# A change to a kernel

A Trainium2 kernel in raw Bass. Each change is traced through the code before it is run; then its result is given, and at the end why.

## The inputs

From the reference program:

~~~python
D_MODEL = 1024
BATCH = 1
SEQ = 512
DEPTH = 1
DEC_BATCH = 8
DEC_SEQ = 16
PAST_LEN = 1024
CHUNK = 64
CONV_W = 4
LRU_WIDTH = 1024
LRU_HEADS = 8
LRU_BLOCK = LRU_WIDTH // LRU_HEADS
LRU_C = 8.0
D_INNER = 2 * D_MODEL
SSD_HEAD_DIM = 64
SSD_HEADS = D_INNER // SSD_HEAD_DIM
SSD_GROUPS = 4
HEADS_PER_GROUP = SSD_HEADS // SSD_GROUPS
D_STATE = 128
SSD_CONV_DIM = D_INNER + 2 * SSD_GROUPS * D_STATE
N_BRANCH = 2
FFN_DIM = 2816
EPS = 1e-6
IN_COLS = 2 * LRU_WIDTH + D_INNER + SSD_CONV_DIM + SSD_HEADS + N_BRANCH * D_MODEL
kernel_name = 'hybrid_rglru_ssd_macaron_stream_step'
~~~

The reference program's inputs, by name, type and shape:

~~~text
x_prompt: float32 [1, 512, 1024]
x_sample: float32 [8, 16, 1024]
state_lru_conv: float32 [1, 8, 3, 1024]
state_lru_h: float32 [1, 8, 1024]
state_ssd_conv: float32 [1, 8, 3, 3072]
state_ssd_h: float32 [1, 8, 32, 64, 128]
norm_ffn1_g: float32 [1, 1024]
ffn1_w_up: float32 [1, 1024, 5632]
ffn1_w_down: float32 [1, 2816, 1024]
norm_mix_g: float32 [1, 1024]
w_in: float32 [1, 1024, 9248]
b_gate: float32 [1, 2048]
lru_conv_w: float32 [1, 4, 1024]
lru_conv_b: float32 [1, 1024]
lru_w_rg: float32 [1, 8, 128, 128]
lru_b_rg: float32 [1, 1024]
lru_w_ig: float32 [1, 8, 128, 128]
lru_b_ig: float32 [1, 1024]
lru_lambda: float32 [1, 1024]
ssd_conv_w: float32 [1, 4, 3072]
ssd_conv_b: float32 [1, 3072]
ssd_dt_bias: float32 [1, 32]
ssd_A_log: float32 [1, 32]
ssd_D: float32 [1, 32]
ssd_norm_g: float32 [1, 2048]
w_br_lru: float32 [1, 1024, 1024]
w_br_ssd: float32 [1, 2048, 1024]
w_out: float32 [1, 1024, 1024]
norm_ffn2_g: float32 [1, 1024]
ffn2_w_up: float32 [1, 1024, 5632]
ffn2_w_down: float32 [1, 2816, 1024]
norm_final_g: float32 [1024]
~~~

## The kernel

This version passes the check below. Parts that the changes do not touch are left out, as marked.

~~~python
from contextlib import ExitStack
import concourse.bass as bass
from concourse import mybir
F32 = mybir.dt.float32
F32R = mybir.dt.float32r
ACT = mybir.ActivationFunctionType
ALU = mybir.AluOpType
P = 128
D_MODEL = 1024
SEQ, DEC_B, DEC_L = 512, 8, 16
TOK = SEQ + DEC_B * DEC_L
HALF = TOK // 2
KT = D_MODEL // P
NT = TOK // P
# ... lines 15 to 17 left out
GROUPS, HPG = 4, 8
PAIRS = HPG // 2
D_INNER = 2048
CONV_TILES = KT + 24
COL_GATE, COL_Z, COL_XBC, COL_DT, COL_MIX = 1024, 2048, 4096, 7168, 7200
HIST = 3
EXT_P = HIST + SEQ
EXT = EXT_P + DEC_B * (HIST + DEC_L)
TAIL = HIST * (1 + DEC_B)
# ... lines 27 to 29 left out
UP_UNITS = [2 * n for n in FFN_GROUPS]
FFN_UNITS = sum(UP_UNITS) + 8 * len(FFN_GROUPS)
PRE_OUTS = 2 + 2 * NT
# ... lines 33 to 42 stand in the diff
U_END, O_FIN = U_FFN2 + FFN_UNITS, O_FFN2 + FFN_UNITS
V_SCW, V_SCB, V_LCB = 0, 96, 120
V_LCW, V_BR, V_BI, V_LAM, V_NF1, V_NMIX, V_NF2, V_SNG, V_BG = (128 + x for x in (0, 32, 40, 48, 56, 64, 72, 80, 96))
V_SET1 = 112
def norm_index(kind):
    return {"ffn1": 0, "mix": 1, "grp": 2, "ffn2": 2 + GROUPS}[kind]
SQ_FFN1, SQ_MIX, SQ_GRP, SQ_FFN2 = 0, KT, 2 * KT, 2 * KT + GROUPS * PAIRS
# ... lines 50 to 59 left out
DT_V, DT_A = 16, 8
N_PARAMS, N_CONST = 17, 18
SEMAPHORES = """const xin0 xin1 xin2 xin3 xin4 params w_in0 w_in1 w_hi_done w_lo_done out_ready out_free
# ... lines 63 to 69 stand in the diff
def halves(ap):
    return ap.rearrange("p (h c) -> p h c", h=2)
def sampled(ap):
    return ap.rearrange("p (b c) -> p b c", b=DEC_B)
def layer(nc, x_prompt, x_sample, state_lru_conv, state_lru_h, state_ssd_conv, state_ssd_h,
# ... lines 75 to 77 left out
          w_br_lru, w_br_ssd, w_out, norm_ffn2_g, ffn2_w_up, ffn2_w_down, norm_final_g,
# ... lines 79 to 81 left out
    with ctx:
        def sb(stack, name, shape, dt=F32):
            return stack.enter_context(nc.sbuf_tensor(name, shape, dt))
        s = {n: ctx.enter_context(nc.semaphore(n)) for n in SEMAPHORES}
        resid = sb(ctx, "resid", [P, KT, TOK])
        act_hi = sb(ctx, "act_hi", [P, KT, TOK], F32R)
        act_lo = sb(ctx, "act_lo", [P, KT, TOK], F32R)
# ... lines 89 to 108 left out
        rtmp = sb(ctx, "rtmp", [P, TOK])
# ... lines 110 to 116 left out
        with ExitStack() as sc:
            h_hi = sb(sc, "h_hi", [P, 8, TOK], F32R)
            h_lo = sb(sc, "h_lo", [P, 8, TOK], F32R)
            ff_t = sb(sc, "ff_t", [P, TOK])
            ff_a = sb(sc, "ff_a", [P, TOK])
            ff_h = sb(sc, "ff_h", [P, TOK])
            tail_rows = sb(sc, "tail_rows", [TAIL, CONV_TILES * P])
            htail_rows = sb(sc, "htail_rows", [1 + DEC_B, D_MODEL])
            g_fin = sb(sc, "g_fin", [P, D_MODEL])
            y_out = sb(sc, "y_out", [P, 2, D_MODEL])
            fin = sb(sc, "fin", [P, 8, NT])
        y_sq = squares[:, :, 0:512]
        mix = ExitStack()
        acc_ssd = sb(mix, "acc_ssd", [P, KT, TOK])
# ... lines 131 to 137 stand in the diff
        with ExitStack() as sc:
            w_gates = sb(sc, "w_gates", [P, 2, P])
            xc, t_r, t_i, l_a, l_t2, l_a2, l_u, g_2, g_q, g_t, h_seq = (
                sb(sc, n, [P, TOK]) for n in
# ... lines 142 to 156 left out
        xf = sb(mix, "xf", [P, PAIRS + 2, TOK])
        sz = sb(mix, "sz", [P, PAIRS, TOK])
# ... lines 159 to 173 left out
        with ExitStack() as sc:
            yn_hi = sb(sc, "yn_hi", [P, PAIRS, TOK], F32R)
            yn_lo = sb(sc, "yn_lo", [P, PAIRS, TOK], F32R)
        mix.close()
        pu = [ctx.enter_context(nc.psum_tensor(f"pu{i}", [P, 2, 512], F32)) for i in range(2)]
# ... lines 179 to 184 stand in the diff
            return pu[o % 2][:, :, 0:HALF]
        FFNS = ((U_FFN1, O_FFN1, 0, ffn1_w_up[0], ffn1_w_down[0]),
                (U_FFN2, O_FFN2, 22, ffn2_w_up[0], ffn2_w_down[0]))
        W_IN = w_in[0]
# ... lines 189 to 191 left out
        def ffn_plan(u, o, ci):
            for gi, n in enumerate(FFN_GROUPS):
# ... lines 194 to 197 left out
        def _(sp):
            def load(k, base, per, i, src, nk=KT, wide=False):
                side = (base + k) % 2
                if not (isinstance(i, int) and base + per * i + k < 2):
                    sp.wait_ge(s["w_lo_done"], per * i + (base + k - 1))
                dst = w_raw[:, side, 0:nk, :]
                if wide:
                    dst = w_raw[:, side, :, :].rearrange("p (k two) c -> p k (two c)", two=2)
                sp.dma_start(dst, src).then_inc(s[f"w_in{side}"], 16)
            def cols(w, c, k0=0, nk=KT, width=P):
                return w[k0 * P:(k0 + nk) * P, bass.ds(c, width)].rearrange("(k p) c -> p k c", p=P)
            def load_ffn(u, o, ci, w_up, w_down, first):
                tile0 = 0
                for gi, n, uu, _, _, ud, _ in ffn_plan(u, o, ci):
# ... lines 212 to 219 left out
                    with sp.Fori(0, KT // 2) as i:
                        for k in range(2):
                            load(k, ud, 2, i, cols(w_down, i * (2 * P) + k * P, tile0, n), n)
                    tile0 += n
            for t in range(NT):
                src = x_prompt[0, t * P:(t + 1) * P, :] if t < NT - 1 else x_sample.rearrange("b l d -> (b l) d")
                sp.dma_start(x_rows[:, t, :], src).then_inc(s[f"xin{t}"], 16)
            load_ffn(*FFNS[0], True)
            with sp.Fori(0, KT) as j:
                for k in range(2):
                    load(k, U_LRU, 2, j, cols(W_IN, j * P + k * COL_GATE))
            load(0, U_DT, 1, 0, cols(W_IN, COL_DT))
            with sp.Fori(0, GROUPS) as g:
                for k in range(PAIRS):
                    load(k, U_GRP, GRP_UNITS, g, cols(W_IN, g * 512 + (COL_XBC + k * P)))
# ... lines 235 to 249 stand in the diff
            load_ffn(*FFNS[1], False)
            for t in range(NT):
                sp.wait_ge(s["out_free"], O_FIN + t + 1)
                dst = y_prompt[0, t * P:(t + 1) * P, :] if t < NT - 1 else y_sample.rearrange("b l d -> (b l) d")
                sp.dma_start(dst, y_out[:, t % 2, :]).then_inc(s["y_dma"], 16)
                if t < NT - 1:
                    sp.wait_ge(s["y_dma"], 16 * (t + 1))
            sp.wait_ge(s["y_dma"], 16 * NT)
        @block.gpsimd
        def _(pool):
# ... lines 260 to 287 left out
            pool.wait_ge(s["out_free"], O_LRU)
            pool.dma_start(x_spill, resid[:, :, :].rearrange("p k t -> p (k t)")).then_inc(s["spill"], 16)
            pool.memset(ext[:, 0:HIST], 0.0).then_inc(s["hist_in"], 1)
            pool.memset(acc_ssd[:, 0, :], 0.0).then_inc(s["htail_in"], 1)
            pool.memset(acc_ssd[:, 1:KT, :], 0.0).then_inc(s["acc_zero"], 1)
            def history(n, c):
                pool.wait_ge(s["conv"], n * 7 + 1)
                dst = ext[:, EXT_P:EXT].rearrange("p (b c) -> p b c", b=DEC_B)[:, :, 0:HIST]
                src = hist[:, bass.ds(c, 1), :].rearrange("p o (b w) -> p (o b) w", b=DEC_B)
                pool.tensor_copy(dst, src).then_inc(s["hist_in"], 1)
            def last_rows(n, c):
                pool.wait_ge(s["ext_in"], n * 3 + 3)
                dst = tail[:, bass.ds(c, 1), :].rearrange("p o w -> p (o w)")
                pool.tensor_copy(dst[:, 0:HIST], ext[:, SEQ:EXT_P]).then_inc(s["tail_in"], 1)
                src = ext[:, EXT_P:EXT].rearrange("p (b c) -> p b c", b=DEC_B)[:, :, DEC_L:DEC_L + HIST]
                pool.tensor_copy(dst[:, HIST:TAIL].rearrange("p (b w) -> p b w", b=DEC_B), src).then_inc(s["tail_in"], 1)
                pool.wait_ge(s["tail_in"], n * 2 + 2)
            with pool.Fori(0, KT) as j:
                pool.wait_ge(s["gates_mm"], j + 1)
                pool.dma_start(w_gates[:, 0, :], lru_w_rg[0, bass.ds(j, 1)].rearrange("o i j -> i (o j)")).then_inc(s["wg_in"], 16)
                pool.dma_start(w_gates[:, 1, :], lru_w_ig[0, bass.ds(j, 1)].rearrange("o i j -> i (o j)")).then_inc(s["wg_in"], 16)
# ... lines 309 to 313 left out
                pool.tensor_copy(dst[:, 1:1 + DEC_B], h_seq[:, SEQ + DEC_L - 1:TOK:DEC_L]).then_inc(s["htail_in"], 1)
# ... lines 315 to 318 left out
            with pool.Fori(0, GROUPS) as g:
                pool.wait_ge(s["out_free"], g * GRP_OUTS + O_GRP)
                pool.dma_start(e_g[:, :], e_spill[bass.ds(g * HPG, HPG), :]).then_inc(s["eg_in"], 16)
                with nc.allow_non_contiguous_dma(reason="one number per head"):
                    pool.dma_start(d_g[:, :], ssd_D[0, bass.ds(g * HPG, HPG)].rearrange("(h o) -> h o", o=1)).then_inc(s["eg_in"], 16)
                pool.memset(ht[:, :, :], 0.0).then_inc(s["ht_zero"], 1)
                def load_state(qq):
                    for a in range(2):
                        pool.dma_start(h0[:, a, :, :], h_src[bass.ds(g * PAIRS + (2 * qq + a), 1)].rearrange(
                            "o r b n -> r (o b) n")).then_inc(s["h0_in"], 16)
# ... lines 329 to 334 left out
                for t in range(NT):
# ... lines 336 to 338 left out
                    for part, dst in ((da_hr, m_hi), (da_lo, m_lo)):
                        col = part[:, t, bass.ds(g * HPG, HPG)]
                        if part is da_hr:
                            col = col.bitcast(F32)
                        pool.tensor_tensor(dst[:, :, :], col.unsqueeze(2).to_broadcast([P, HPG, P]), le,
# ... lines 344 to 347 left out
                                   ALU.mult).then_inc(s["bseq"], 1)
                pool.wait_ge(s["hs_out"], g * 64 + 32)
# ... lines 350 to 355 stand in the diff
            pool.dma_start(lru_conv_p[0, 0], tail_rows[0:HIST, 0:D_MODEL]).then_inc(s["tails_out"], 16)
            pool.dma_start(ssd_conv_p[0, 0], tail_rows[0:HIST, D_MODEL:]).then_inc(s["tails_out"], 16)
            pool.dma_start(lru_conv_s[0].rearrange("b w c -> (b w) c"), tail_rows[HIST:TAIL, 0:D_MODEL]).then_inc(s["tails_out"], 16)
            pool.dma_start(ssd_conv_s[0].rearrange("b w c -> (b w) c"), tail_rows[HIST:TAIL, D_MODEL:]).then_inc(s["tails_out"], 16)
            pool.dma_start(lru_h_p[0], htail_rows[0:1, :]).then_inc(s["tails_out"], 16)
            pool.dma_start(lru_h_s[0], htail_rows[1:1 + DEC_B, :]).then_inc(s["tails_out"], 16)
            pool.dma_start(g_fin[:, :], norm_final_g.rearrange("(o d) -> o d", o=1).to_broadcast([P, D_MODEL])).then_inc(s["gfin"], 16)
# ... lines 363 to 365 left out
        def _(pe):
            def open_out(o):
                if not (isinstance(o, int) and o < 2):
                    pe.wait_ge(s["out_free"], o - 1)
            def products(dst, side, tiles, hi, lo, ready=None):
                n, at, ins = 3 * len(tiles), 0, None
                for k, c in tiles:
                    if ready:
                        ready(k)
                    for w, a in ((w_hi, hi), (w_hi, lo), (w_lo, hi)):
                        for h in range(2):
                            ins = pe.matmul(dst[:, h, :], w[:, side, c, :], a[:, k, h * HALF:(h + 1) * HALF],
                                            start=(at == 0), stop=(at == n - 1))
                        at += 1
                ins.then_inc(s["out_ready"], 1)
            def unit(ub, ob, per_u, per_o, i, hi, lo, nk=KT, ready=None):
                pe.wait_ge(s["w_lo_done"], i * per_u + (ub + 1))
                open_out(i * per_o + ob)
                products(out(ob), ub % 2, [(t, t) for t in range(nk)], hi, lo, ready)
# ... lines 385 to 392 left out
            def ffn(u, o, ci, sq0):
                norm_sum(sq0, KT)
                def cut(k):
                    pe.wait_ge(s["xl_done"], sq0 + (k + 1))
                for gi, n, uu, ou, cc, ud, od in ffn_plan(u, o, ci):
                    with pe.Fori(0, n) as i:
                        for k in range(2):
                            unit(uu + k, ou + k, 2, 2, i, act_hi, act_lo,
                                 ready=cut if gi == 0 and k == 0 else None)
# ... lines 402 to 431 left out
            with pe.Fori(0, KT) as j:
                for k in range(2):
                    unit(U_LRU + k, O_LRU + k, 2, 2, j, act_hi, act_lo,
                         ready=(lambda t: pe.wait_ge(s["xl_done"], SQ_MIX + t + 1)) if k == 0 else None)
# ... lines 436 to 457 left out
            with pe.Fori(0, GROUPS) as g:
                def grp_unit(k, nk=KT):
                    unit(U_GRP + k, O_GRP + k, GRP_UNITS, GRP_OUTS, g, act_hi, act_lo)
                def sv(t, step):
                    pe.wait_ge(s["ssd_v"], g * SV_GRP + (SV * t + step))
                def scores(t):
                    tile = slice(t * P, (t + 1) * P)
                    if t == 0:
                        pe.wait_ge(s["xb_out"], g * 6 + 6)
# ... lines 467 to 479 left out
                    else:
                        pe.wait_ge(s["hp_cp"], g + 1)
# ... lines 482 to 487 left out
                def inner(t):
# ... lines 489 to 493 left out
                    ins.then_inc(s["ssd_p"], 1)
                    for q in range(PAIRS):
# ... lines 496 to 501 stand in the diff
                for q in range(PAIRS):
                    c = q * (DEC_B + 1)
                    pe.matmul(pn[1][:, 0, c:c + DEC_B], sel[:, q, :], e_g[:, SEQ + DEC_L - 1:TOK:DEC_L],
                              start=True, stop=True)
# ... lines 506 to 514 stand in the diff
                    for q in range(PAIRS):
                        ins = pe.matmul(pn[0][:, 1, q * P:(q + 1) * P],
                                        ht[:, 2 * q:2 * q + 2, :].rearrange("n a b -> n (a b)"),
                                        xf[:, PAIRS + 1, t * P:(t + 1) * P], start=True, stop=True)
# ... lines 519 to 525 left out
                ins.then_inc(s["hp_mm"], 1)
                scores(NT - 1)
                inner(NT - 1)
                pe.wait_ge(s["bseq"], g + 1)
# ... lines 530 to 543 stand in the diff
                                            xf[:, PAIRS + 1, c:c + DEC_L], start=True, stop=True)
# ... lines 545 to 551 stand in the diff
                            ins = pe.matmul(pu[o % 2][:, b, :], xdd[:, 2 * q:2 * q + 2, :].rearrange("p h d -> p (h d)"),
# ... lines 553 to 572 stand in the diff
                         ready=(lambda t: pe.wait_ge(s["ml_done"], t + 1)) if k == 0 else None)
            for a in range(4):
                o = O_TAIL + a
# ... lines 576 to 585 left out
            pe.wait_ge(s["out_free"], O_FIN)
# ... lines 587 to 593 left out
        def _(act):
            def cut_weights(u, per, i):
                side = u % 2
                act.wait_ge(s[f"w_in{side}"], i * (8 * per) + 16 * (u // 2 + 1))
                act.activation(w_hi[:, side, :, :], w_raw[:, side, :, :], ACT.Copy).then_inc(s["w_hi_done"], 1)
            def take(u, o, per_u, per_o, i, ahead=True):
                act.wait_ge(s["out_ready"], i * per_o + (o + 1))
                if ahead:
                    cut_weights(u + 2, per_u, i)
            def norm(n, sq0, src, count, scale, ready):
                for k in range(count):
                    ready(k)
                    if k >= 2:
                        act.wait_ge(s["sq_summed"], sq0 + (k - 1))
                    act.activation(squares[:, k % 2, :], src[:, k, :], ACT.Square).then_inc(s["sq_done"], 1)
                act.wait_ge(s["sq_summed"], sq0 + count)
                act.activation(halves(rtmp[:, :]), pn[0][:, :, 0:HALF], ACT.Ln, scale=scale,
                               bias=eps_col[:, 0:1]).then_inc(s["rs_act"], 1)
                act.wait_ge(s["rs_act"], n * 2 + 1)
                act.activation(rstd[:, :], rtmp[:, :], ACT.Exp, scale=-0.5).then_inc(s["rs_act"], 1)
# ... lines 614 to 617 left out
            def ffn(u, o, ci, n_norm, sq0, final):
                norm(n_norm, sq0, resid, KT, 1.0 / D_MODEL, lambda k: act.wait_ge(s["out_free"], o))
                norm_cut(sq0, KT, act_hi)
                for gi, n, uu, ou, cc, ud, od in ffn_plan(u, o, ci):
                    with act.Fori(0, n) as i:
                        take(uu, ou, 2, 2, i)
                        act.activation(halves(ff_t[:, :]), out(ou), ACT.Tanh, scale=0.5).then_inc(s["ff_th"], 1)
                        take(uu + 1, ou + 1, 2, 2, i)
                        act.wait_ge(s["out_free"], i * 2 + (ou + 2))
                        act.activation(feature_tile(h_hi, i), ff_h[:, :], ACT.Copy).then_inc(s["ff_hi"], 1)
# ... lines 628 to 638 left out
            for src, t, r in rows:
                act.dma_start(vec_rows[r:r + src.shape[0], t, :], src).then_inc(s["params"], 16)
            act.dma_start(hist_rows[:, 0:D_MODEL], state_lru_conv[0].rearrange("b w c -> (b w) c")).then_inc(s["params"], 16)
            act.dma_start(hist_rows[:, D_MODEL:], state_ssd_conv[0].rearrange("b w c -> (b w) c")).then_inc(s["params"], 16)
# ... lines 643 to 654 left out
            act.activation(lam_t[:, 1, :], lam_t[:, 0, :], ACT.Exp, scale=-1.0).then_inc(s["start_a"], 1)
# ... lines 656 to 658 left out
            norm(1, SQ_MIX, resid, KT, 1.0 / D_MODEL, lambda k: act.wait_ge(s["out_free"], O_LRU))
            norm_cut(SQ_MIX, KT, act_hi)
            def to_ext(o, per_o, i, n):
                act.wait_ge(s["hist_in"], n + 2)
                act.activation(ext[:, HIST:HIST + HALF], pu[o % 2][:, 0, 0:HALF], ACT.Copy).then_inc(s["ext_in"], 1)
                act.activation(ext[:, HIST + HALF:EXT_P], pu[o % 2][:, 1, 0:SEQ - HALF], ACT.Copy).then_inc(s["ext_in"], 1)
                act.activation(ext[:, EXT_P:EXT].rearrange("p (b c) -> p b c", b=DEC_B)[:, :, HIST:],
                               sampled(pu[o % 2][:, 1, SEQ - HALF:HALF]), ACT.Copy).then_inc(s["ext_in"], 1)
            with act.Fori(0, KT) as j:
# ... lines 668 to 674 left out
                act.activation(halves(g_2[:, :]), out(O_LRU + 1), ACT.Square).then_inc(s["lru_a"], 1)
                act.wait_ge(s["gates_mm"], j + 2)
                act.activation(halves(t_r[:, :]), pn[0][:, :, 0:HALF], ACT.Tanh, scale=0.5,
                               bias=v(j + V_BR)).then_inc(s["lru_a"], 1)
                act.activation(halves(t_i[:, :]), pn[1][:, :, 0:HALF], ACT.Tanh, scale=0.5,
                               bias=v(j + V_BI)).then_inc(s["lru_a"], 1)
                lv(LV_Q)
                act.activation(g_t[:, :], g_q[:, :], ACT.Tanh, scale=GELU_C).then_inc(s["lru_a"], 1)
                lv(LV_LA)
                act.activation(l_a[:, :], t_r[:, :], ACT.Exp).then_inc(s["lru_a"], 1)
                act.activation(l_t2[:, :], t_r[:, :], ACT.Tanh).then_inc(s["lru_a"], 1)
# ... lines 686 to 688 left out
                act.activation(l_u[:, :], l_t2[:, :], ACT.Sqrt, scale=-1.0).then_inc(s["lru_a"], 1)
            take(U_DT, O_DT, 1, 1, 0)
            act.wait_ge(s["out_free"], O_DT + 1)
            act.activation(dt_e[:, :], dt_x[:, :], ACT.Abs).then_inc(s["dt_a"], 1)
            act.wait_ge(s["dt_a"], 1)
            act.activation(dt_e[:, :], dt_e[:, :], ACT.Exp, scale=-1.0).then_inc(s["dt_a"], 1)
# ... lines 695 to 699 left out
            act.wait_ge(s["dt_v"], 14)
            act.activation(da_hr[:, :, :], da_col[:, :, :], ACT.Copy).then_inc(s["dt_a"], 1)
            act.wait_ge(s["dt_p"], 2)
# ... lines 703 to 752 stand in the diff
                    take(U_OUT + k, O_OUT + k, 2, 2, i)
            ffn(U_FFN2, O_FFN2, 22, 2 + GROUPS, SQ_FFN2, True)
# ... lines 755 to 763 left out
        def _(dve):
            def stt(dst, a, scalar, b, op0, op1):
                return dve.scalar_tensor_tensor(out=dst, in0=a, scalar=scalar, in1=b, op0=op0, op1=op1)
            def cut_weights(u, per, i):
                side = u % 2
                dve.wait_ge(s["w_hi_done"], i * per + (u + 1))
                dve.tensor_tensor(w_lo[:, side, :, :], w_raw[:, side, :, :], w_hi[:, side, :, :].bitcast(F32),
                                  ALU.subtract).then_inc(s["w_lo_done"], 1)
            def take(u, o, per_u, per_o, i, ahead=True):
                if ahead:
                    cut_weights(u + 2, per_u, i)
                dve.wait_ge(s["out_ready"], i * per_o + (o + 1))
            def norm(n, sq0, src, count, scale, gain, hi, lo):
                dve.wait_ge(s["rs_act"], n * 2 + 2)
                var, r, t = rvar[:, :], rstd[:, :], rtmp[:, :]
                steps = [lambda: dve.tensor_scalar(halves(var), pn[0][:, :, 0:HALF], scale, EPS, ALU.mult, ALU.add),
                         lambda: dve.tensor_tensor(t, var, r, ALU.mult),
                         lambda: dve.tensor_tensor(t, t, r, ALU.mult),
                         lambda: dve.tensor_scalar(t, t, -0.5, 1.5, ALU.mult, ALU.add),
                         lambda: dve.tensor_tensor(r, r, t, ALU.mult)]
                for j, step in enumerate(steps):
                    step().then_inc(s["rs_step"], 1)
                    dve.wait_ge(s["rs_step"], n * 5 + (j + 1))
                def rest(k):
                    dve.wait_ge(s["xh_done"], sq0 + (k + 1))
                    dve.tensor_tensor(lo[:, k, :], squares[:, k % 2, :], hi[:, k, :].bitcast(F32),
                                      ALU.subtract).then_inc(s["xl_done"], 1)
                for k in range(count):
                    if k >= 2:
                        rest(k - 2)
                        dve.wait_ge(s["xl_done"], sq0 + (k - 1))
                    stt(squares[:, k % 2, :], src[:, k, :], v(gain(k)), r, ALU.mult, ALU.mult).then_inc(s["xn_done"], 1)
                for k in range(count - 2, count):
                    rest(k)
            def ffn(u, o, ci, n_norm, sq0, gain, final):
                norm(n_norm, sq0, resid, KT, 1.0 / D_MODEL, lambda k: gain + k, act_hi, act_lo)
                for gi, n, uu, ou, cc, ud, od in ffn_plan(u, o, ci):
                    with dve.Fori(0, n) as i:
                        take(uu, ou, 2, 2, i)
                        dve.wait_ge(s["ff_th"], i + (cc + 1))
                        stt(halves(ff_a[:, :]), halves(ff_t[:, :]), 1.0, out(ou), ALU.add, ALU.mult).then_inc(s["out_free"], 1)
                        take(uu + 1, ou + 1, 2, 2, i)
                        dve.wait_ge(s["out_free"], i * 2 + (ou + 1))
                        dve.tensor_tensor(halves(ff_h[:, :]), halves(ff_a[:, :]), out(ou + 1), ALU.mult).then_inc(s["out_free"], 1)
# ... lines 808 to 834 left out
            dve.tensor_copy(hist[:, :, :].rearrange("p (b c) w -> p b (c w)", b=2), pu[0][:, :, 0:384]).then_inc(s["out_free"], 1)
            dve.wait_ge(s["out_ready"], 2 * NT + 2)
            chained("start_v", 0, dve.tensor_copy(vec[:, :], pu[1][:, 0, 0:240]), 1)
            dve.tensor_copy(h0_lru[:, :, :].rearrange("p k b -> p (k b)"), pu[1][:, 1, 0:KT * DEC_B]).then_inc(s["out_free"], 1)
# ... lines 839 to 855 left out
            def convolve(dst, n, per_o, i, o, w, step, bias):
                dve.wait_ge(s["ext_in"], n * 3 + 3)
                es_ = ext[:, EXT_P:EXT].rearrange("p (b c) -> p b c", b=DEC_B)
                dp, ds = dst[:, 0:SEQ], sampled(dst[:, SEQ:TOK])
                dve.tensor_scalar(dp, ext[:, 0:SEQ], v(w), v(bias), ALU.mult, ALU.add).then_inc(s["out_free"], 1)
# ... lines 861 to 869 left out
            with dve.Fori(0, KT) as j:
# ... lines 871 to 887 left out
                stt(halves(g_t[:, :]), halves(g_t[:, :]), 1.0, out(O_LRU + 1), ALU.add, ALU.mult).then_inc(s["out_free"], 1)
# ... lines 889 to 901 left out
                dve.wait_ge(s["out_free"], j * 2 + (O_LRU + 2))
                done(stt(feature_tile(resid, j), g_t[:, :], 0.5, h_seq[:, :], ALU.mult, ALU.mult))
            take(U_DT, O_DT, 1, 1, 0)
            dve.tensor_scalar(halves(dt_x[:, :]), out(O_DT)[0:HEADS], head_vec[:, 0:1], None, ALU.add).then_inc(s["out_free"], 1)
# ... lines 906 to 925 left out
            with dve.Fori(0, GROUPS) as g:
# ... lines 927 to 931 left out
                    dve.wait_ge(s["ssd_a"], g * (SA * NT) + (SA * t + step))
                def sv(t, step):
# ... lines 934 to 939 stand in the diff
                    convolve(xf[:, k, :], g * 6 + (KT + k), GRP_OUTS, g, O_GRP + k, c + V_SCW, 24, c + V_SCB)
                    dve.wait_ge(s["xb_th"], g * 6 + (k + 1))
# ... lines 942 to 947 stand in the diff
                    sa(t, SA_BT)
                    done(dve.tensor_tensor(cbm[:, :], pn[0][:, 1, P:2 * P], le_mask[:, t // (NT - 1), :], ALU.mult))
                    x_tok = pn[0][:, 0, :].rearrange("p (h d) -> p h d", h=HPG)
                    done(dve.tensor_tensor(xd[:, :, :], x_tok, per_head(dt_col[:, t, bass.ds(g * HPG, HPG)]), ALU.mult))
                    done(dve.tensor_tensor(xdd[:, :, :], x_tok, per_head(dd_col[:, t, bass.ds(g * HPG, HPG)]), ALU.mult))
# ... lines 953 to 967 stand in the diff
                            for a in range(2):
                                q = 2 * qq + a
                                dec = eq[:, q * (DEC_B + 1):q * (DEC_B + 1) + DEC_B]
# ... lines 971 to 981 stand in the diff
                    done(dve.tensor_tensor(yv, pn[0][:, 1, :], es, ALU.mult))
                    sv(t, SV_T1)
                    done(dve.tensor_tensor(yv, yv, pn[0][:, 0, :], ALU.add))
                    sv(t, SV_T2)
                    for q in range(PAIRS):
                        c = q * (DEC_B + 1) + DEC_B
                        ins = stt(xf[:, q, tile], xf[:, q, tile], eq[:, c:c + 1], y_t[:, q, :], ALU.mult, ALU.add)
                    done(ins)
                    if t < NT - 1:
                        done(dve.tensor_tensor(ht[:, :, :], ht[:, :, :], per_head(e_tot[:, t, bass.ds(g * HPG, HPG)]), ALU.mult))
# ... lines 992 to 994 left out
                        done(dve.tensor_tensor(hv, hv, pn[1][:, 1, :], ALU.add))
                    if t == NT - 2:
                        dve.wait_ge(s["hp_mm"], g + 1)
                        dve.tensor_copy(hp_rows[:, :, :].rearrange("p q n -> p (q n)"), pn[1][:, 1, :]).then_inc(s["hp_cp"], 1)
# ... lines 999 to 1032 stand in the diff
                dve.tensor_tensor(act_lo[:, k, :], resid[:, k, :], act_hi[:, k, :].bitcast(F32), ALU.subtract).then_inc(s["ml_done"], 1)
            dve.wait_ge(s["reload"], 16)
            dve.wait_ge(s["ml_done"], KT)
            with dve.Fori(0, KT // 2) as i:
                for k in range(2):
                    take(U_OUT + k, O_OUT + k, 2, 2, i)
                    stt(halves(feature_tile(resid, i * 2 + k)), out(O_OUT + k), 0.5,
                        halves(feature_tile(x_res, i * 2 + k)), ALU.mult, ALU.add).then_inc(s["out_free"], 1)
            for a in range(5):
                o = O_TAIL + a
                dve.wait_ge(s["out_ready"], o + 1)
                dst, rows_ = (tail_rows[:, a * D_MODEL:(a + 1) * D_MODEL], TAIL) if a < 4 else (htail_rows[:, :], 1 + DEC_B)
                dve.tensor_copy(dst.rearrange("p (b c) -> p b c", b=2), pu[o % 2][0:rows_, :, :]).then_inc(s["out_free"], 1)
            ffn(U_FFN2, O_FFN2, 22, 2 + GROUPS, SQ_FFN2, V_NF2, True)
            dve.wait_ge(s["gfin"], 16)
            for t in range(NT):
# ... lines 1049 to 1059 left out
                stt(y_out[:, t % 2, :].rearrange("p (b c) -> p b c", b=2), pu[(O_FIN + t) % 2][:, :, :], f[5],
                    g_fin[:, :].rearrange("p (b c) -> p b c", b=2), ALU.mult, ALU.mult).then_inc(s["out_free"], 1)
# ... lines 1062 to 1085 left out
~~~

## The check

Each version is built for the chip and then run in the instruction-level simulator with its race detector on. The run must end, and the outputs must be finite and agree with the reference within bounds. A version can fail by a data race, a semaphore race, a deadlock, NaN or inf, wrong values, a read of memory that it has not written, or a refusal by the build. The simulator fills memory that was never written with NaN and refuses most reads of bytes that still belong to an earlier tile. The race detector takes semaphore waits and drains, with what follows from them, as order. Queue order serves between TensorE's matmuls and transposes, except in the row-tile case below; on another engine it does not order a compute instruction's write after an earlier compute instruction's read, whatever the distance. It also counts as data races, when nothing orders them, two engines on one PSUM bank and 32-partition quadrant, reads included; two matmuls from different row tiles of one tiling mode into one bank and quadrant; and two Pool instructions in which different Q7 cores both read or both write the same 16 partitions, the cores being counted from each operand's start partition. A wait on an engine's compute instruction covers its earlier compute instructions. Most reads of SBUF or PSUM bytes last written under another tensor's name are refused, padding included.

## Change 1, to the kernel above

~~~diff
--- before.py
+++ after.py
@@ -33,10 +33,15 @@
 U_FFN1, O_FFN1 = 0, PRE_OUTS
 U_LRU, O_LRU = U_FFN1 + FFN_UNITS, O_FFN1 + FFN_UNITS
 U_DT, O_DT = U_LRU + 2 * KT, O_LRU + 2 * KT
-GRP_UNITS, GRP_OUTS = 14, 26
+GRP_UNITS, GRP_OUTS = 18, 30
+UG_Z, UG_MIX, UG_BR = 6, 10, 14
+OG_Z = 6
+OG_MIX = (10, 15, 20, 21)
+OG_OLD, OG_NEW = (11, 16), (13, 18)
+OG_BR = 22
 U_GRP, O_GRP = U_DT + 1, O_DT + 1
 U_MRG, O_MRG = U_GRP + GROUPS * GRP_UNITS, O_GRP + GROUPS * GRP_OUTS
-U_OUT, O_OUT = U_MRG + 3 * KT, O_MRG + 3 * KT
+U_OUT, O_OUT = U_MRG + KT, O_MRG + KT
 O_TAIL = O_OUT + KT
 TAIL_OUTS = 5
 U_FFN2, O_FFN2 = U_OUT + KT, O_TAIL + TAIL_OUTS
@@ -63,7 +68,7 @@
 sq_done sq_summed rs_act rs_step xn_done xh_done xl_done ff_th ff_hi ff_lo start_v start_a
 hist_in ext_in conv tail_in wg_in gates_mm lru_v lru_a htail_in spill e_out eg_in
 dt_v dt_a dt_p gtr xb_th xb_out z_th z_out eq_mm eq_cp m_built ht_zero ssd_p ssd_a ssd_v bseq
-h0_in hs_step hs_out hp_mm hp_cp hp_out yz acc_zero mg_a mg_v yl_hi_done yl_lo_done
+h0_in hs_step hs_out hp_mm hp_cp hp_out yz acc_zero gate_th gate_out gate_in mg_b mg_v yl_hi_done yl_lo_done
 mh_done ml_done reload tails_out gfin fin_a fin_v y_dma""".split()
 def feature_tile(buf, i):
     return buf[:, bass.ds(i, 1), :].rearrange("p o n -> p (o n)")
@@ -131,7 +136,8 @@
         with ExitStack() as mrg:
             yl_hi = sb(mrg, "yl_hi", [P, KT, TOK], F32R)
             yl_lo = sb(mrg, "yl_lo", [P, KT, TOK], F32R)
-            m_t, m_a, m_b = (sb(mrg, n, [P, TOK]) for n in ("m_t", "m_a", "m_b"))
+            gates = sb(mrg, "gates", [P, 2, 2 * TOK])
+            m_a, m_b = (sb(mrg, n, [P, TOK]) for n in ("m_a", "m_b"))
         with ExitStack() as ob:
             x_res = sb(ob, "x_res", [P, KT, TOK])
         ext = sb(mix, "ext", [P, EXT])
@@ -179,6 +185,8 @@
         pn = [ctx.enter_context(nc.psum_tensor(f"pn{i}", [P, 2, 512], F32)) for i in range(2)]
         x_spill = nc.dram_tensor("x_spill", [P, KT * TOK], F32, kind="Internal").ap()
         e_spill = nc.dram_tensor("e_spill", [HEADS, TOK], F32, kind="Internal").ap()
+        gate_spill = nc.dram_tensor("gate_spill", [KT, P, 2 * TOK], F32, kind="Internal").ap()
+        gate_buf = (rtmp[:, :], ext[:, HIST:HIST + TOK], ext[:, HIST:HIST + TOK], rtmp[:, :])
         def v(col, n=1):
             return vec[:, bass.ds(col, n)]
         def out(o):
@@ -235,15 +243,20 @@
                 for k in range(2):
                     load(4 + k, U_GRP, GRP_UNITS, g, cols(W_IN, g * P + (COL_XBC + D_INNER + k * 512)))
                 for k in range(PAIRS):
-                    load(6 + k, U_GRP, GRP_UNITS, g, cols(W_IN, g * 512 + (COL_Z + k * P)))
+                    load(UG_Z + k, U_GRP, GRP_UNITS, g, cols(W_IN, g * 512 + (COL_Z + k * P)))
+                for f in range(4):
+                    m, kind = divmod(f, 2)
+                    load(UG_MIX + f, U_GRP, GRP_UNITS, g, cols(W_IN, g * 256 + (COL_MIX + kind * D_MODEL + m * P)))
                 for r in range(4):
                     src = w_br_ssd[0][bass.ds(g * 512, 512), 256 * r:256 * (r + 1)].rearrange("(k p) c -> p k c", p=P)
-                    load(10 + r, U_GRP, GRP_UNITS, g, src, wide=True)
+                    load(UG_BR + r, U_GRP, GRP_UNITS, g, src, wide=True)
+            sp.wait_ge(s["gate_out"], GROUPS * 64)
             with sp.Fori(1, KT // 2 + 1) as i1:
                 for m in range(2):
-                    load(3 * m, U_MRG - 6, 6, i1, cols(W_IN, i1 * 256 + (COL_MIX - 256 + m * P)))
-                    load(3 * m + 1, U_MRG - 6, 6, i1, cols(W_IN, i1 * 256 + (COL_MIX + D_MODEL - 256 + m * P)))
-                    load(3 * m + 2, U_MRG - 6, 6, i1, cols(w_br_lru[0], i1 * 256 + (m * P - 256)))
+                    load(m, U_MRG - 2, 2, i1, cols(w_br_lru[0], i1 * 256 + (m * P - 256)))
+                    sp.wait_ge(s["mg_v"], i1 * 2 + (m - 1))
+                    sp.dma_start(gates[:, m, :], gate_spill[bass.ds(i1 * 2 + (m - 2), 1)].rearrange(
+                        "o p t -> p (o t)")).then_inc(s["gate_in"], 16)
             with sp.Fori(0, KT // 2) as i:
                 for k in range(2):
                     load(k, U_OUT, 2, i, cols(w_out[0], i * 256 + k * P))
@@ -350,6 +363,7 @@
                 load_state(1)
                 pool.wait_ge(s["hs_out"], g * 64 + 64)
                 pool.wait_ge(s["hp_out"], g * 16 + 16)
+                pool.wait_ge(s["gate_out"], g * 64 + 48)
             pool.wait_ge(s["out_free"], O_OUT)
             pool.dma_start(x_res[:, :, :].rearrange("p k t -> p (k t)"), x_spill).then_inc(s["reload"], 16)
             pool.wait_ge(s["out_free"], O_TAIL + TAIL_OUTS)
@@ -496,6 +510,8 @@
                         ins = pe.matmul(pn[1][:, 0, q * P:(q + 1) * P], sel[:, q, :], e_g[:, t * P:(t + 1) * P],
                                         start=True, stop=True)
                     ins.then_inc(s["ssd_p"], 1)
+                def gate_unit(f):
+                    unit(U_GRP + UG_MIX + f, O_GRP + OG_MIX[f], GRP_UNITS, GRP_OUTS, g, act_hi, act_lo)
                 for k in range(PAIRS + 2):
                     grp_unit(k)
                 pe.wait_ge(s["eg_in"], g * 32 + 32)
@@ -506,9 +522,13 @@
                     ins = pe.matmul(pn[1][:, 0, c + DEC_B:c + DEC_B + 1], sel[:, q, :], d_g[:, :],
                                     start=True, stop=True)
                 ins.then_inc(s["eq_mm"], 1)
+                grp_unit(UG_Z)
                 for t in range(NT - 1):
                     scores(t)
-                    grp_unit(PAIRS + 2 + t)
+                    if t < NT - 2:
+                        grp_unit(UG_Z + t + 1)
+                    else:
+                        gate_unit(0)
                     inner(t)
                     if t == 0:
                         pe.wait_ge(s["ht_zero"], g + 1)
@@ -530,14 +550,14 @@
                 for qq in range(2):
                     pe.wait_ge(s["h0_in"], g * 64 + 32 * (qq + 1))
                     for a in range(2):
-                        o = O_GRP + 10 + 4 * qq + a
+                        o = O_GRP + OG_OLD[qq] + a
                         open_out(g * GRP_OUTS + o)
                         for b in range(DEC_B):
                             ins = pe.transpose(pu[o % 2][:, b // 4, (b % 4) * P:(b % 4 + 1) * P], h0[:, a, b, :], ident[:, :])
                         ins.then_inc(s["out_ready"], 1)
                     for a in range(2):
                         q = 2 * qq + a
-                        pe.wait_ge(s["out_free"], g * GRP_OUTS + (O_GRP + 10 + 4 * qq + a + 1))
+                        pe.wait_ge(s["out_free"], g * GRP_OUTS + (O_GRP + OG_OLD[qq] + a + 1))
                         for b in range(DEC_B):
                             c = SEQ + b * DEC_L
                             ins = pe.matmul(pn[0][:, 1, q * P + b * DEC_L:q * P + (b + 1) * DEC_L], h0_t[:, a, b, :],
@@ -545,7 +565,7 @@
                     if qq == 1:
                         ins.then_inc(s["ssd_p"], 1)
                     for a in range(2):
-                        o = O_GRP + 12 + 4 * qq + a
+                        o = O_GRP + OG_NEW[qq] + a
                         open_out(g * GRP_OUTS + o)
                         q = 2 * qq + a
                         for b in range(2):
@@ -553,20 +573,21 @@
                                             b_seq[:, 4 * b:4 * b + 4, :].rearrange("p b n -> p (b n)"),
                                             start=True, stop=True)
                         ins.then_inc(s["out_ready"], 1)
+                    gate_unit(1 + qq)
                 norm_sum(g * PAIRS + SQ_GRP, PAIRS)
-                pe.wait_ge(s["xl_done"], g * PAIRS + (SQ_GRP + PAIRS))
+                gate_unit(3)
                 for r in range(4):
-                    pe.wait_ge(s["w_lo_done"], g * GRP_UNITS + (U_GRP + 10 + r + 1))
+                    pe.wait_ge(s["w_lo_done"], g * GRP_UNITS + (U_GRP + UG_BR + r + 1))
                     for m in range(2):
-                        o = O_GRP + 18 + 2 * r + m
+                        o = O_GRP + OG_BR + 2 * r + m
                         open_out(g * GRP_OUTS + o)
-                        products(out(o), (U_GRP + 10 + r) % 2, [(k, 2 * k + m) for k in range(PAIRS)], yn_hi, yn_lo)
+                        products(out(o), (U_GRP + UG_BR + r) % 2, [(k, 2 * k + m) for k in range(PAIRS)], yn_hi, yn_lo,
+                                 ready=(lambda k: pe.wait_ge(s["xl_done"], g * PAIRS + (SQ_GRP + k + 1)))
+                                 if r == 0 and m == 0 else None)
             with pe.Fori(0, KT // 2) as i:
                 for m in range(2):
-                    for k in range(2):
-                        unit(U_MRG + 3 * m + k, O_MRG + 3 * m + k, 6, 6, i, act_hi, act_lo)
-                    pe.wait_ge(s["yl_lo_done"], KT)
-                    unit(U_MRG + 3 * m + 2, O_MRG + 3 * m + 2, 6, 6, i, yl_hi, yl_lo)
+                    unit(U_MRG + m, O_MRG + m, 2, 2, i, yl_hi, yl_lo,
+                         ready=(lambda t: pe.wait_ge(s["yl_lo_done"], t + 1)) if m == 0 else None)
             with pe.Fori(0, KT // 2) as i:
                 for k in range(2):
                     unit(U_OUT + k, O_OUT + k, 2, 2, i, act_hi, act_lo,
@@ -703,50 +724,76 @@
             act.activation(dd_col[:, :, :].rearrange("p t h -> p (t h)"), pn[1][:, 0, 0:NT * HEADS], ACT.Exp).then_inc(s["dt_a"], 1)
             act.activation(e_tot[:, :, :].rearrange("p t h -> p (t h)"), pn[1][:, 1, 0:(NT - 1) * HEADS], ACT.Exp).then_inc(s["dt_a"], 1)
             with act.Fori(0, GROUPS) as g:
+                def silu_z(q):
+                    k = UG_Z + q
+                    take(U_GRP + k, O_GRP + k, GRP_UNITS, GRP_OUTS, g)
+                    act.wait_ge(s["out_free"], g * GRP_OUTS + (O_GRP + k))
+                    act.activation(halves(rtmp[:, :]), out(O_GRP + k), ACT.Tanh, scale=0.5).then_inc(s["z_th"], 1)
+                def gate(f):
+                    m, kind = divmod(f, 2)
+                    o = O_GRP + OG_MIX[f]
+                    take(U_GRP + UG_MIX + f, o, GRP_UNITS, GRP_OUTS, g)
+                    act.wait_ge(s["out_free"], g * GRP_OUTS + o)
+                    if f > 0:
+                        act.wait_ge(s["gate_out"], g * 64 + 16 * f)
+                    act.activation(halves(gate_buf[f]), out(o), ACT.Tanh, scale=0.5,
+                                   bias=v(g * 2 + (V_BG + kind * KT + m))).then_inc(s["gate_th"], 1)
+                def gate_store(f):
+                    m, kind = divmod(f, 2)
+                    act.wait_ge(s["out_free"], g * GRP_OUTS + (O_GRP + OG_MIX[f] + 1))
+                    act.dma_start(gate_spill[bass.ds(g * 2 + m, 1), :, kind * TOK:(kind + 1) * TOK].rearrange(
+                        "o p t -> p (o t)"), gate_buf[f]).then_inc(s["gate_out"], 16)
                 for k in range(PAIRS + 2):
                     take(U_GRP + k, O_GRP + k, GRP_UNITS, GRP_OUTS, g)
                     to_ext(O_GRP + k, GRP_OUTS, g, g * 6 + (KT + k))
                     act.wait_ge(s["conv"], g * 42 + (7 * (KT + k + 1) + 1))
                     act.activation(rtmp[:, :], xf[:, k, :], ACT.Tanh).then_inc(s["xb_th"], 1)
+                act.wait_ge(s["xb_out"], g * 6 + 6)
+                silu_z(0)
                 for t in range(NT):
                     act.wait_ge(s["ssd_p"], g * SP_GRP + (SP * t + SP_CB))
                     act.activation(b_tok[:, :], pn[0][:, 1, 0:P], ACT.Copy).then_inc(s["ssd_a"], 1)
                     act.wait_ge(s["ssd_p"], g * SP_GRP + (SP * t + SP_SEG))
                     act.activation(lmat[:, :, :].rearrange("p (b h) l -> p b (h l)", b=2), pn[1][:, :, :],
                                    ACT.Exp).then_inc(s["ssd_a"], 1)
-                    if t < NT - 1:
-                        k = PAIRS + 2 + t
-                        take(U_GRP + k, O_GRP + k, GRP_UNITS, GRP_OUTS, g)
-                        act.activation(halves(rtmp[:, :]), out(O_GRP + k), ACT.Tanh, scale=0.5).then_inc(s["z_th"], 1)
+                    if t < NT - 2:
+                        silu_z(t + 1)
+                    elif t == NT - 2:
+                        gate(0)
                     act.wait_ge(s["ssd_p"], g * SP_GRP + (SP * t + SP_E))
                     act.activation(es, pn[1][:, 0, :], ACT.Copy).then_inc(s["ssd_a"], 1)
                     if t == NT - 2:
+                        gate_store(0)
                         act.wait_ge(s["hp_cp"], g + 1)
                         act.dma_start(hp_dst[:, bass.ds(g * PAIRS, PAIRS), :], hp_rows[:, :, :]).then_inc(s["hp_out"], 16)
                 for qq in range(2):
                     for a in range(2):
-                        act.wait_ge(s["out_free"], g * GRP_OUTS + (O_GRP + 12 + 4 * qq + a + 1))
+                        act.wait_ge(s["out_free"], g * GRP_OUTS + (O_GRP + OG_NEW[qq] + a + 1))
                         act.dma_start(h_dst[bass.ds(g * PAIRS + (2 * qq + a), 1)].rearrange("o r b n -> r (o b) n"),
                                       h0[:, a, :, :]).then_inc(s["hs_out"], 16)
-                norm(g + 2, g * PAIRS + SQ_GRP, xf, PAIRS, 0.25 / 512,
-                     lambda k: act.wait_ge(s["yz"], g * PAIRS + (k + 1)))
+                    if qq == 0:
+                        gate(1)
+                        gate_store(1)
+                def squared(k):
+                    act.wait_ge(s["yz"], g * PAIRS + (k + 1))
+                    if k == 2:
+                        gate(2)
+                        gate_store(2)
+                norm(g + 2, g * PAIRS + SQ_GRP, xf, PAIRS, 0.25 / 512, squared)
                 norm_cut(g * PAIRS + SQ_GRP, PAIRS, yn_hi)
+                gate(3)
+                gate_store(3)
                 for r in range(4):
-                    take(U_GRP + 10 + r, O_GRP + 18 + 2 * r + 1, GRP_UNITS, GRP_OUTS, g)
+                    take(U_GRP + UG_BR + r, O_GRP + OG_BR + 2 * r + 1, GRP_UNITS, GRP_OUTS, g)
+                act.wait_ge(s["gate_out"], g * 64 + 64)
             act.wait_ge(s["out_free"], O_MRG)
             for k in range(KT):
                 act.activation(yl_hi[:, k, :], resid[:, k, :], ACT.Copy).then_inc(s["yl_hi_done"], 1)
             with act.Fori(0, KT // 2) as i:
                 for m in range(2):
-                    for k, col in enumerate((V_BG, V_BG + KT)):
-                        take(U_MRG + 3 * m + k, O_MRG + 3 * m + k, 6, 6, i)
-                        act.activation(halves(m_t[:, :]), out(O_MRG + 3 * m + k), ACT.Tanh, scale=0.5,
-                                       bias=v(i * 2 + (col + m))).then_inc(s["mg_a"], 1)
-                        if k == 0:
-                            act.wait_ge(s["out_free"], i * 6 + (O_MRG + 3 * m + 1))
-                    take(U_MRG + 3 * m + 2, O_MRG + 3 * m + 2, 6, 6, i)
+                    take(U_MRG + m, O_MRG + m, 2, 2, i)
             for k in range(KT):
-                act.wait_ge(s["mg_v"], KT + 1)
+                act.wait_ge(s["mg_v"], k + 3)
                 act.activation(act_hi[:, k, :], resid[:, k, :], ACT.Copy).then_inc(s["mh_done"], 1)
             with act.Fori(0, KT // 2) as i:
                 for k in range(2):
@@ -934,6 +981,15 @@
                     dve.wait_ge(s["ssd_v"], g * SV_GRP + (SV * t + step))
                 def per_head(ap):
                     return ap.unsqueeze(2).to_broadcast([P, HPG, HD])
+                def silu_z(q):
+                    k = UG_Z + q
+                    take(U_GRP + k, O_GRP + k, GRP_UNITS, GRP_OUTS, g)
+                    dve.wait_ge(s["z_th"], g * PAIRS + (q + 1))
+                    stt(halves(sz[:, q, :]), halves(rtmp[:, :]), 1.0, out(O_GRP + k), ALU.add, ALU.mult).then_inc(s["out_free"], 1)
+                def gate(f):
+                    take(U_GRP + UG_MIX + f, O_GRP + OG_MIX[f], GRP_UNITS, GRP_OUTS, g)
+                    dve.wait_ge(s["gate_th"], g * 4 + (f + 1))
+                    dve.tensor_scalar(gate_buf[f], gate_buf[f], 1.0, None, ALU.add).then_inc(s["out_free"], 1)
                 for k in range(PAIRS + 2):
                     take(U_GRP + k, O_GRP + k, GRP_UNITS, GRP_OUTS, g)
                     c = g * PAIRS + k if k < PAIRS else g + (16 + 4 * (k - PAIRS))
@@ -942,6 +998,7 @@
                     stt(xf[:, k, :], rtmp[:, :], 1.0, xf[:, k, :], ALU.add, ALU.mult).then_inc(s["xb_out"], 1)
                 dve.wait_ge(s["eq_mm"], g + 1)
                 dve.tensor_copy(eq[:, :], pn[1][:, 0, 0:PAIRS * (DEC_B + 1)]).then_inc(s["eq_cp"], 1)
+                silu_z(0)
                 for t in range(NT):
                     tile = slice(t * P, (t + 1) * P)
                     sp_(t, SP_CB)
@@ -953,15 +1010,14 @@
                     sa(t, SA_L)
                     sv(t, SV_CBM)
                     done(dve.tensor_tensor(lmat[:, :, :], lmat[:, :, :], cbm[:, :].unsqueeze(1).to_broadcast([P, HPG, P]), ALU.mult))
-                    if t < NT - 1:
-                        k = PAIRS + 2 + t
-                        take(U_GRP + k, O_GRP + k, GRP_UNITS, GRP_OUTS, g)
-                        dve.wait_ge(s["z_th"], g * PAIRS + (t + 1))
-                        stt(halves(sz[:, t, :]), halves(rtmp[:, :]), 1.0, out(O_GRP + k), ALU.add, ALU.mult).then_inc(s["out_free"], 1)
+                    if t < NT - 2:
+                        silu_z(t + 1)
+                    elif t == NT - 2:
+                        gate(0)
                     else:
                         for qq in range(2):
                             for a in range(2):
-                                o = O_GRP + 10 + 4 * qq + a
+                                o = O_GRP + OG_OLD[qq] + a
                                 dve.wait_ge(s["out_ready"], g * GRP_OUTS + (o + 1))
                                 dve.tensor_copy(h0_t[:, a, :, :].rearrange("p (c b) n -> p c (b n)", c=2),
                                                 pu[o % 2][:, :, :]).then_inc(s["out_free"], 1)
@@ -971,11 +1027,13 @@
                                 dve.tensor_tensor(h0[:, a, :, :], h0[:, a, :, :],
                                                   dec.unsqueeze(2).to_broadcast([P, DEC_B, NS]), ALU.mult).then_inc(s["hs_step"], 1)
                             for a in range(2):
-                                o = O_GRP + 12 + 4 * qq + a
+                                o = O_GRP + OG_NEW[qq] + a
                                 dve.wait_ge(s["out_ready"], g * GRP_OUTS + (o + 1))
                                 dve.wait_ge(s["hs_step"], g * 4 + (2 * qq + a + 1))
                                 hv = h0[:, a, :, :].rearrange("p (c b) n -> p c (b n)", c=2)
                                 dve.tensor_tensor(hv, hv, pu[o % 2][:, :, :], ALU.add).then_inc(s["out_free"], 1)
+                            if qq == 0:
+                                gate(1)
                     sp_(t, SP_YO)
                     sa(t, SA_ES)
                     yv = y_t.rearrange("p q l -> p (q l)")
@@ -999,34 +1057,33 @@
                 sv(NT - 1, SV_Y)
                 for q in range(PAIRS):
                     dve.tensor_tensor(xf[:, q, :], xf[:, q, :], sz[:, q, :], ALU.mult).then_inc(s["yz"], 1)
+                gate(2)
                 norm(g + 2, g * PAIRS + SQ_GRP, xf, PAIRS, 0.25 / 512, lambda k: g * PAIRS + (V_SNG + k), yn_hi, yn_lo)
+                gate(3)
                 dve.wait_ge(s["acc_zero"], 1)
                 for r in range(4):
                     for m in range(2):
-                        o = O_GRP + 18 + 2 * r + m
+                        o = O_GRP + OG_BR + 2 * r + m
                         if m == 1:
-                            cut_weights(U_GRP + 12 + r, GRP_UNITS, g)
+                            cut_weights(U_GRP + UG_BR + 2 + r, GRP_UNITS, g)
                         dve.wait_ge(s["out_ready"], g * GRP_OUTS + (o + 1))
                         acc = halves(acc_ssd[:, 2 * r + m, :])
                         dve.tensor_tensor(acc, acc, out(o), ALU.add).then_inc(s["out_free"], 1)
+            for k in range(2):
+                dve.memset(m_a[:, k:k + 1], 0.0).then_inc(s["mg_v"], 1)
             for k in range(KT):
                 dve.wait_ge(s["yl_hi_done"], k + 1)
                 dve.tensor_tensor(yl_lo[:, k, :], resid[:, k, :], yl_hi[:, k, :].bitcast(F32), ALU.subtract).then_inc(s["yl_lo_done"], 1)
             dve.wait_ge(s["yl_lo_done"], KT)
-            dve.memset(m_a[:, 0:1], 0.0).then_inc(s["mg_v"], 1)
             with dve.Fori(0, KT // 2) as i:
                 for m in range(2):
-                    take(U_MRG + 3 * m, O_MRG + 3 * m, 6, 6, i)
-                    dve.wait_ge(s["mg_a"], i * 4 + (2 * m + 1))
-                    dve.wait_ge(s["mg_v"], i * 2 + (m + 1))
-                    dve.tensor_scalar(m_a[:, :], m_t[:, :], 1.0, None, ALU.add).then_inc(s["out_free"], 1)
-                    take(U_MRG + 3 * m + 1, O_MRG + 3 * m + 1, 6, 6, i)
-                    dve.wait_ge(s["mg_a"], i * 4 + (2 * m + 2))
-                    stt(m_b[:, :], m_t[:, :], 1.0, feature_tile(acc_ssd, i * 2 + m), ALU.add, ALU.mult).then_inc(s["out_free"], 1)
-                    take(U_MRG + 3 * m + 2, O_MRG + 3 * m + 2, 6, 6, i)
-                    dve.wait_ge(s["out_free"], i * 6 + (O_MRG + 3 * m + 2))
-                    dve.tensor_tensor(halves(m_a[:, :]), halves(m_a[:, :]), out(O_MRG + 3 * m + 2), ALU.mult).then_inc(s["out_free"], 1)
-                    dve.wait_ge(s["out_free"], i * 6 + (O_MRG + 3 * m + 3))
+                    dve.wait_ge(s["gate_in"], i * 32 + 16 * (m + 1))
+                    dve.wait_ge(s["mg_v"], i * 2 + (m + 2))
+                    dve.tensor_tensor(m_b[:, :], gates[:, m, TOK:], feature_tile(acc_ssd, i * 2 + m), ALU.mult).then_inc(s["mg_b"], 1)
+                    take(U_MRG + m, O_MRG + m, 2, 2, i)
+                    dve.tensor_tensor(halves(m_a[:, :]), halves(gates[:, m, 0:TOK]), out(O_MRG + m), ALU.mult).then_inc(s["out_free"], 1)
+                    dve.wait_ge(s["out_free"], i * 2 + (O_MRG + m + 1))
+                    dve.wait_ge(s["mg_b"], i * 2 + (m + 1))
                     dve.tensor_tensor(feature_tile(resid, i * 2 + m), m_a[:, :], m_b[:, :], ALU.add).then_inc(s["mg_v"], 1)
             for k in range(KT):
                 dve.wait_ge(s["mh_done"], k + 1)
~~~

### Trace

1. Hunks in order.
 - Constants: GRP_UNITS 18, GRP_OUTS 30, offset tables for outs, merge reduced to KT units and KT outs.
 - Semaphores: mg_a goes; gate_th, gate_out, gate_in, mg_b arrive.
 - SBUF: m_t is replaced by gates [P,2,1280]. DRAM gate_spill is new, and gate_buf aliases rtmp and ext.
 - SP: four mix loads per group. The merge loop loads one w_br_lru unit and one gates DMA per m.
 - Pool: wait on gate_out at the group's end.
 - PE: z units start earlier, gate units are interleaved, merge has one unit per tile.
 - ACT: silu_z, gate, gate_store; the merge only takes.
 - DVE: `silu_z` and `gate`, two memsets on mg_v, a shorter merge.

2. Do the outs run without a gap? Outs 0-5 are x/B/C and 6-9 are z. Out 10 is gate 0, 11,12 old state, 13,14 new state, 15 gate 1. Then 16,17 old, 18,19 new, 20 gate 2, 21 gate 3, and 22-29 branch. That is 30. PE issues them in that order: z0 before the loop, z1-z3 at t=0,1,2, gate 0 at t=3 (NT=5), gate 1 and gate 2 after the two qq passes, gate 3 after norm_sum. DVE frees them in the same order, so the numbering closes.

3. Units: 0-5, z 6-9, mix 10-13, branch 14-17. ACT and DVE each take 10 at t=3, 11 after qq=0, 12 as gate(2), 13 as gate(3), then 14-17. `take` cuts u+2, so 12 and 13 are cut by gates 0 and 1, and 14 and 15 by gates 2 and 3. The last group's r=2,3 cut U_MRG and U_MRG+1. With per=18, the w_in threshold moves by 8*18=144=9*16 per group, matching nine loads a side. It closes.

4. Can gate(2), placed inside ACT's norm, deadlock? `squared(2)` waits for yz of k=2, which DVE issues before its own gate(2). ACT then needs out_ready for out 20. PE issues gate_unit(2) before norm_sum, needing only out 18 freed and unit 12's weights from step 3. DVE's gate(2) waits for ACT's w_hi_done and gate_th, both issued without waiting on DVE's norm. ACT continues to sq_summed after the store. gate(3) needs unit 13, cut in gate(1). No cycle is found.

5. rtmp: gate 0's store reads it. ACT's gate(1) waits for `gate_out` at g*64+16 before norm's Ln rewrites rtmp. Gate 3 writes rtmp after norm_cut, whose xn_done waits follow DVE's rs_step waits, so norm's use of rtmp is over. The store is awaited at g*64+64 before the next group's Tanh. It closes.

6. ext: gates 1 and 2 write columns 3 to 642, leaving the zeros in 0:3. Pool's last_rows waits for tail_in. Its later bseq is awaited by PE before out 15, which ACT's gate(1) awaits. The placement of the group's history calls stands in left-out lines. Next-group writes by Pool in its loop body come after `pool.wait_ge(s["gate_out"], g * 64 + 48)`, so a history call there finds stores 1 and 2 complete.

7. Does gate_out mix increments? gate(f) waits for 16*f before it writes, and the store follows. Group end waits for 64. One store is in flight at a time, so 16, 32, 48 and 64 each have one meaning. This closes.

8. Space and aliasing: the mrg scope grows from 48640 to 56320 bytes per partition, inside a region that mix shares. Offsets of h0 and hp_rows lie in left-out lines, so whether the added 7680 bytes meet them cannot be shown. ext and xf are safe from yl_hi: ACT waits for gate_out 64 and out_free O_MRG first.

9. Merge, DVE side. The memsets bring mg_v to 2. Trip i=0,m=0 waits for gate_in 16 and mg_v 2, writes m_b, takes the unit, writes m_a, waits for out_free and mg_b, and adds (mg_v 3). Trip m=1 waits for mg_v 3, i=1,m=0 for 4, and i=3,m=1 for 9. So m_a and m_b are not rewritten before the add has read them. The gates reads precede the add through out_free and mg_b. ACT's `k + 3` matches tile k's add.

10. Merge, SP side. The gates DMA for i1=1,m=0 waits for mg_v 1, and for m=1 for mg_v 2. For i1=2,m=0 it waits for 3, after tile 0 is consumed. Buffer reuse is ordered.

11. Is the count on gate_in equally ordered? Every gates DMA does `.then_inc(s["gate_in"], 16)`. The first is issued at mg_v 1. Before the second stand only load(1)'s wait, w_lo_done at 2+(U_MRG-2)+0=U_MRG, and mg_v at 2. The former comes from cutting the last group's unit 17, the latter from a memset before DVE's first gate_in wait. Neither requires the first DMA to finish, and SP has no wait on gate_in.

12. DVE then runs `dve.wait_ge(s["gate_in"], i * 32 + 16 * (m + 1))`, which is 16 at i=0,m=0. Both DMAs can be in flight. The Trainium skill's page "DMA: Bandwidth & Descriptors" says completion is not FIFO per issuing engine, and that two DMAs in flight on one semaphore can fill each other's count. Could SP's queue save it? By that page, no. So 16 can be met in part by the second DMA's increments, while gates[:,0,:] is still arriving.

13. The middle trips repeat it. The DMA for tile 2 is released by mg_v 3, which follows gate_in 16 but not 32. The wait for 32 guarding tile 1 can then be filled by tile 2's increments. At tile 7, threshold 128 is the full total and is unambiguous; the earlier ones are not.

14. Do the other streams share this shape? w_in0 and w_in1 split the weight loads by side, xin0 to xin4 split the row loads, and y_dma waits for each store before the next issue. h0_in and eg_in are awaited only at the sum of a pair. gate_in alone is awaited at a partial count with another increment outstanding that did not wait for the counted ones.

15. Weighing: counts, cuts and buffer reuse are consistent. The aliasing of step 8 is undecided by the printed lines. The gate_in overlap is present in the program's order whatever the timing, at the first merge tile. It also leaves the gates read unordered with its write, but the first thing wrong is a wait that different DMAs' increments can meet. The forecast is a semaphore race on gate_in.

Verdict before the run: it fails with a semaphore race (chance of passing: 10 in 100).

### Result

The version deadlocked.

~~~text
DeadlockException: Deadlock detected!
simulate(): machine quiescent with 42 timeline(s) still parked — deadlock:
  core 0 I-1141: parked on SemWait { wait: SyncWait { sync_type: semaphore, id: 112, ant_name: Some("out_free"), wait_mode: sem_ge_imm, wait_value: Some(225), wait_reg: None }, receive_overhead_ns: 8 }
  core 0 I-3560: parked on SemWait { wait: SyncWait { sync_type: semaphore, id: 167, ant_name: Some("yl_lo_done"), wait_mode: sem_ge_imm, wait_value: Some(1), wait_reg: None }, receive_overhead_ns: 29 }
~~~

## Trying a fix

The message prints two of 42 parked timelines: Pool's wait on `out_free` for 225, which is `O_OUT`, and PE's on `yl_lo_done` for 1 in the first merge unit. The cycle lies before both. SP issues `load(0, ...)` for `U_MRG`, then waits for `mg_v` 1 ahead of `load(1, ...)`. DVE's memsets raise `mg_v` only after its group loop. There the last group's r=3 pass runs `cut_weights` for `U_MRG + 1`, which needs ACT's cut, which needs that unseen load. The added `mg_v` wait between the loads sets it off; step 11 missed it. One repair is to issue both loads before the wait. Releasing `mg_v` earlier would expose mix buffers. Steps 12 and 13's shared `gate_in` count also needs a cure, here one semaphore per side, and h0 or `hp_rows` likely need guarding from `gates`.

~~~diff
--- before.py
+++ after.py
@@ -69,5 +69,5 @@
 hist_in ext_in conv tail_in wg_in gates_mm lru_v lru_a htail_in spill e_out eg_in
 dt_v dt_a dt_p gtr xb_th xb_out z_th z_out eq_mm eq_cp m_built ht_zero ssd_p ssd_a ssd_v bseq
-h0_in hs_step hs_out hp_mm hp_cp hp_out yz acc_zero gate_th gate_out gate_in mg_b mg_v yl_hi_done yl_lo_done
+h0_in hs_step hs_out hp_mm hp_cp hp_out yz acc_zero gate_th gate_out gate_in0 gate_in1 mg_b mg_v yl_hi_done yl_lo_done
 mh_done ml_done reload tails_out gfin fin_a fin_v y_dma""".split()
 def feature_tile(buf, i):
@@ -137,6 +137,6 @@
             yl_hi = sb(mrg, "yl_hi", [P, KT, TOK], F32R)
             yl_lo = sb(mrg, "yl_lo", [P, KT, TOK], F32R)
+            m_a, m_b = (sb(mrg, n, [P, TOK]) for n in ("m_a", "m_b"))
             gates = sb(mrg, "gates", [P, 2, 2 * TOK])
-            m_a, m_b = (sb(mrg, n, [P, TOK]) for n in ("m_a", "m_b"))
         with ExitStack() as ob:
             x_res = sb(ob, "x_res", [P, KT, TOK])
@@ -252,10 +252,13 @@
                     load(UG_BR + r, U_GRP, GRP_UNITS, g, src, wide=True)
             sp.wait_ge(s["gate_out"], GROUPS * 64)
+            sp.wait_ge(s["hs_out"], GROUPS * 64)
+            sp.wait_ge(s["hp_out"], GROUPS * 16)
             with sp.Fori(1, KT // 2 + 1) as i1:
                 for m in range(2):
                     load(m, U_MRG - 2, 2, i1, cols(w_br_lru[0], i1 * 256 + (m * P - 256)))
+                for m in range(2):
                     sp.wait_ge(s["mg_v"], i1 * 2 + (m - 1))
                     sp.dma_start(gates[:, m, :], gate_spill[bass.ds(i1 * 2 + (m - 2), 1)].rearrange(
-                        "o p t -> p (o t)")).then_inc(s["gate_in"], 16)
+                        "o p t -> p (o t)")).then_inc(s[f"gate_in{m}"], 16)
             with sp.Fori(0, KT // 2) as i:
                 for k in range(2):
@@ -1078,5 +1081,5 @@
             with dve.Fori(0, KT // 2) as i:
                 for m in range(2):
-                    dve.wait_ge(s["gate_in"], i * 32 + 16 * (m + 1))
+                    dve.wait_ge(s[f"gate_in{m}"], i * 16 + 16)
                     dve.wait_ge(s["mg_v"], i * 2 + (m + 2))
                     dve.tensor_tensor(m_b[:, :], gates[:, m, TOK:], feature_tile(acc_ssd, i * 2 + m), ALU.mult).then_inc(s["mg_b"], 1)
~~~

Both of the first trip's merge loads now depend only on weight cuts and on stores that the last group issues before its branch units, so DVE can leave the last group and raise `mg_v`. In later trips each load needs a cut from a tile whose gates came a trip earlier, so no cycle returns. Each side's next gates DMA follows the wait on its previous count. `m_a` and `m_b` fall inside the space the old merge used, and SP's two added waits cover the state stores. Left-out buffer offsets and `history` placement remain the risk. Chance of passing: 77 in 100.

The patched version passed the check.

The pass confirms that the cycle is gone; the patched version was not run on a chip. The patch cures the fault and keeps the change. The `hs_out` and `hp_out` waits and the swapped allocation guess at left-out offsets and may be more order than needed; no hunk ran alone. "from a tile whose gates came a trip earlier" is false: trip 2 needs the last group's cuts, and later trips need cuts from tiles whose gates came two trips earlier.

## Why change 1 failed

The deciding rule comes from the code: each engine takes its waits in program order, so a load stays unissued behind a wait whose increment stands after that load's consumer. Before the change SP's merge loop held only loads, and these waited on nothing but `w_lo_done`, so the weights that the last group cuts ahead were always within reach. A chip would hang too, since the cycle depends on no timing (not run).

The trace in hindsight. Step 3 stated that "The last group's r=2,3 cut U_MRG and U_MRG+1" and closed on the w_in count. It assumed those loads could be issued at that point. Step 10 looked only at the gates buffer's reuse, and step 4 sought a cycle only around gate(2) and gate(3). Step 11 placed the memset before DVE's first gate_in wait, but never asked whether DVE reaches it.

The second fault, the shared gate_in of steps 11 to 13, rests on the skill page about completion order and was never reached in the failing run. The patched version lacks it: it has `then_inc(s[f"gate_in{m}"], 16)`, and the next DMA on each side waits for the mg_v of a tile whose own gate wait came earlier. The ranking in step 15 was wrong, since the deadlock comes before any gates DMA, and so was its statement that the cuts are consistent.

To carry over. When a wait is put ahead of a load on an issuing queue, find what consumes that load, ahead of time included, and check that the awaited increment does not depend on that consumer, whether by its own engine's program order or through another engine.
